# A change to a kernel

A Trainium2 kernel in raw Bass. Each change is traced through the code before it is run; then its result is given, and at the end why.

## The inputs

From the reference program:

~~~python
D_MODEL = 1024
BATCH = 1
SEQ = 1024
DEPTH = 1
DEC_BATCH = 1
DEC_SEQ = 32
PAST_LEN = 512
CHUNK = 64
EPS = 1e-6
GLA_HEADS = 4
GLA_DK = D_MODEL // 8
GLA_DV = D_MODEL // 4
GLA_LOWRANK = 16
GLA_TAU = 16.0
GLA_BLOCK = 16
DIFF_HEADS = 8
DIFF_HD = D_MODEL // (2 * DIFF_HEADS)
DIFF_VD = 2 * DIFF_HD
ROPE_THETA = 10000.0
Q_BLOCK = 128
PEER_HEADS = 8
PEER_NKEYS = 128
PEER_NEXPERTS = PEER_NKEYS * PEER_NKEYS
PEER_DKEY = 256
PEER_TOPK = 16
PEER_BLOCK = 256
GLA_QK_W = GLA_HEADS * GLA_DK
GLA_V_W = GLA_HEADS * GLA_DV
DIFF_QK_W = DIFF_HEADS * 2 * DIFF_HD
DIFF_V_W = DIFF_HEADS * DIFF_VD
IN_SIZES = (GLA_QK_W, GLA_QK_W, GLA_V_W, GLA_V_W, GLA_LOWRANK, DIFF_QK_W, DIFF_QK_W, DIFF_V_W, 2 * D_MODEL)
IN_WIDTH = 2 * GLA_QK_W + 2 * GLA_V_W + GLA_LOWRANK + 2 * DIFF_QK_W + DIFF_V_W + 2 * D_MODEL
kernel_name = 'hybrid_gla_diffattn_peer_stream_step'
F32 = jnp.float32
~~~

The reference program's inputs, by name, type and shape:

~~~text
x_prompt: float32 [1, 1024, 1024]
x_sample: float32 [1, 32, 1024]
c_prompt: float32 [1, 1024]
c_sample: float32 [1, 1024]
cache_k: float32 [1, 1, 512, 8, 128]
cache_v: float32 [1, 1, 512, 8, 128]
state_gla: float32 [1, 1, 4, 128, 256]
norm1_gain: float32 [1, 1024]
norm2_gain: float32 [1, 1024]
w_mod: float32 [1, 1024, 6144]
b_mod: float32 [1, 6144]
w_in: float32 [1, 1024, 8208]
w_alpha: float32 [1, 16, 512]
b_alpha: float32 [1, 512]
gla_gain: float32 [1, 256]
w_gla_out: float32 [1, 1024, 1024]
q_gain: float32 [1, 2, 64]
k_gain: float32 [1, 2, 64]
lam_q1: float32 [1, 64]
lam_k1: float32 [1, 64]
lam_q2: float32 [1, 64]
lam_k2: float32 [1, 64]
diff_gain: float32 [1, 128]
w_diff_out: float32 [1, 1024, 1024]
w_out: float32 [1, 1024, 1024]
w_pq: float32 [1, 1024, 2048]
sub_keys1: float32 [1, 128, 128]
sub_keys2: float32 [1, 128, 128]
peer_u: float32 [1, 16384, 1024]
peer_v: float32 [1, 16384, 1024]
~~~

## The kernel

This version passes the check below. Parts that the changes do not touch are left out, as marked.

~~~python
import concourse.bass as bass
from concourse import mybir
from contextlib import ExitStack
F32 = mybir.dt.float32
U32 = mybir.dt.uint32
ACT = mybir.ActivationFunctionType
ALU = mybir.AluOpType
AX = mybir.AxisListType
D = 1024
P = 128
KC = D // P
SEQ, DEC = 1024, 32
# ... lines 13 to 21 left out
BANK = 512
CH = 256
# ... lines 24 to 32 left out
FIRST = [g[0] for g in GROUPS]
# ... lines 34 to 51 left out
CONSTS = (("ident", P), ("causal", P), ("gla_gain", GDV), ("qk_gain", 2 * P), ("cos", (NT + 1) * HD // 2), ("sin", (NT + 1) * HD // 2),
          ("diff_gain", VD), ("w_low", KC * GLR), ("b_alpha", GH), ("sub", 2 * NKEY), ("lam", 4 * HD), ("stack", T),
# ... lines 54 to 77 left out
def weight_order(g):
# ... lines 79 to 90 left out
    for m in range(4):
        names += [("ga", m), ("go", m), ("gb", m), ("do", m)]
# ... lines 93 to 207 left out
def attend_costs(g):
    units, plan = ATTEND[g][:2]
    out = []
    for p in plan:
        c = 1.0
        if p["score"] is not None:
            keys = key_count(GROUPS[g][units[p["score"]][1]])
            c += 0.8 + 0.0035 * keys if keys <= BANK else 0.005 * keys
# ... lines 216 to 276 left out
        before = [("weigh", b - 1)] if b else []
# ... lines 278 to 286 left out
def trunk(nc, d):
# ... lines 288 to 291 left out
    def take(key, among):
        b = among[turn[0] % len(among)]
        turn[0] += 1
        sessions[key] = (b, counts[b])
        counts[b] += 1
        return sessions[key]
    used = []
    with ExitStack() as ctx:
# ... lines 300 to 309 left out
        at, consts = 0, {}
        for name, size in CONSTS:
            consts[name] = cst[:, at:at + size]
            at += size
        ident, causal, gla_gain = consts["ident"], consts["causal"], consts["gla_gain"]
        gains = consts["qk_gain"].rearrange("p (a c) -> p a c", a=2)
        cos, sin = (consts[n].rearrange("p (t c) -> p t c", c=HD // 2) for n in ("cos", "sin"))
        diff_gain, wl = consts["diff_gain"], consts["w_low"].rearrange("p (k c) -> p k c", k=KC)
        ba, subT = consts["b_alpha"], consts["sub"].rearrange("p (i n) -> p i n", i=2)
        lamv = consts["lam"].rearrange("p (a c) -> p a c", a=4)
        stack, half, iota = consts["stack"], consts["half"].rearrange("p (c t) -> p c t", c=2), consts["iota"]
# ... lines 321 to 326 left out
        W = [sb(f"w{i}", [P, KC * CH]) for i in range(NW)]
# ... lines 328 to 338 left out
        vst = area(2048, VBUF * CH, VBUF)
        rsq, rxa, rxb = area(7936, CH), area(9216, CH), area(9472, CH)
        ry, tab = area(9728, 6 * CH, 3, 2), area(11264, 2 * 2 * P, 2, 2)
# ... lines 342 to 348 left out
        prob, mixT = area(6144, 4 * SEQ, 2, 2), area(10240, 2 * BANK, 2)
# ... lines 350 to 379 left out
        partial = sb("rt_partial", [P, BANK])
# ... lines 381 to 383 left out
        mbias = ring[RING - 1][:, 0:6 * CH].rearrange("p (m c) -> p m c", c=CH)
        mrow = ring[RING - 1][:, 6 * CH:8 * CH].rearrange("p (m c) -> p m c", c=CH)
        mgain = ring[RING - 2][:, 0:2 * CH].rearrange("p (m c) -> p m c", c=CH)
        k_first = ring[RING - 3][:, 0:D].rearrange("p (h t) -> p h t", h=DH)
        v_first = ring[RING - 3][:, D:2 * D].rearrange("p (h c) -> p h c", h=DH)
        pair = [ctx.enter_context(nc.psum_tensor(f"pair{m}", [P, 2 * BANK], F32)) for m in range(2)]
        single = [ctx.enter_context(nc.psum_tensor(f"bank{b}", [P, BANK], F32)) for b in (4, 5)]
        bank = [pair[b // 2][:, b % 2 * BANK:(b % 2 + 1) * BANK] for b in range(4)] + [s[:] for s in single]
        acc = [ctx.enter_context(nc.psum_tensor(f"rt_acc{u}", [P, BANK], F32)) for u in range(2)]
        ALL = list(range(6))
        const_in, filled, act_step, dve_step = sem("const_in"), sem("filled"), sem("act_step"), sem("dve_step")
        w_in = [sem(f"w_in{i}") for i in range(NW)]
        bank_made = [sem(f"bank_made{b}") for b in range(6)]
        bank_free = [sem(f"bank_free{b}") for b in range(6)]
        bias_in, c_in, c_ready, md_part, md_row = sems("md", "bias_in c_in c_ready part row")
        late_made, late_free, kv_first = sem("md_late_made"), sem("md_late_free"), sem("at_first_in")
        md_out = [sem(f"md_out{i}") for i in range(2)]
        lam_ready, lam_exp, lam_done = sems("lam", "ready exp done")
        x_in = [sem(f"n_x_in{i}") for i in range(2)]
        n_squared, n_rstd, n_scaled = sems("n", "squared rstd scaled")
        rp_squared, rp_summed, rp_rstd, rp_summit, rp_scaled = sems("rp", "squared summed rstd rotated scaled")
        kr_out = [sem(f"rp_kr_out{i}") for i in range(3)]
        kt_out = [sem(f"rp_kt_out{i}") for i in range(KBUF)]
        v_out = [sem(f"dv_out{i}") for i in range(VBUF)]
        la_logged, la_ready = sems("la", "logged ready")
        gl_blocked, gl_decays, gl_keyed, gl_squared, gl_rstd, gl_tanh, gl_gated = sems(
            "gl", "blocked decays keyed squared rstd tanh gated")
        st_in, st_out = sems("st", "in out")
        at_scored, at_maxed, at_exped = ([sem(f"at_{n}{m}") for m in range(2)] for n in ("scored", "maxed", "exped"))
        at_mixed, at_turned, at_copied, at_applied, at_rescaled, at_summed, at_rooted, at_gained = sems(
            "at", "mixed turned copied applied rescaled summed rooted gained")
        mg_tanh, mg_done = sems("mg", "tanh done")
        x1_in, gate_in, scale_in, shift_in = sems("mx", "x1_in gate_in scale_in shift_in")
        mx_squared, mx_rstd, mx_shifted, x1_out = sems("mx", "squared rstd shifted x1_out")
        h2_out = [sem(f"mx_h2_out{i}") for i in range(2)]
        gate2_in, idx_ready, shifted, exped, prob_ready = sems("rt", "gate2_in idx_ready shifted exped prob_ready")
        dotted, gelued, weighted, added, copied, folded, gated2, y_ready = sems(
            "rt", "dotted gelued weighted added copied folded gated2 y_ready")
        rt_step = sem("rt_step")
        idx_in, prob_in, tokens_in, rows_in, y_out = ([sem(f"rt_{n}{u}") for u in range(2)]
                                                      for n in ("idx_in", "prob_in", "tokens_in", "rows_in", "y_out"))
        spread = sem("rt_spread")
        slot_in = [sem(f"rt_slot_in{s}", True) for s in range(RING)]
        block = ctx.enter_context(nc.Block())
        def places(g):
            return [(ti, t, ti * P, width(t)) for ti, t in enumerate(GROUPS[g])]
        def gla_units(g, last):
            return [(ti, t, ti * P, width(t), j) for ti, t in enumerate(GROUPS[g]) if (t == NT) == bool(last) for j in range(2)]
        def gla_base(g, p, last):
            n = len(GROUPS[g])
            return 4 * FIRST[g] + p * 2 * n + (len(gla_units(g, 0)) if last else 0)
        def y_place(kind, g, i):
            return g * 8 + (0 if kind == "dk" else 4) + i
        def rows_stored(j):
            return sum(len(GROUPS[i // 8]) for i in range(j % 3, j + 1, 3) if i % 8 < 4)
        def values_stored(g, i):
            return (4 * (FIRST[g] + len(GROUPS[g])) + VBUF - 1 - i) // VBUF
        def scale_of(g):
            return scale2 if NT in GROUPS[g] else gate1[:, 1, :]
        def sig_of(u):
            return sig[:, u // 4 % 2, u % 2, :]
        kv_done = []
        for g in range(NG):
            last = {}
            for k, row in enumerate(ATTEND[g][1]):
                if row["score"] is not None:
                    last[kv_load_of(g, row["score"])] = k
                if row["apply"] is not None:
                    m = kv_load_of(g, row["apply"][0]) + kv_lag(g)
                    last[m] = max(k, last.get(m, k))
            kv_done.append({k: [m for m in sorted(last) if last[m] == k] for k in set(last.values())})
        session_of, last_turn, out_session = {}, {}, {}
        for g in range(NG):
            for row in ATTEND[g][1]:
                out_session.update({(g, h): s for h, s in row["out"]})
                if row["turn"] is not None:
                    x, first, last, G, s = row["turn"]
                    session_of[G] = s
                    last_turn[g, x] = (G, s)
        @block.tensor
        def _(pe):
            pe.wait_ge(const_in, 32)
            pe.wait_ge(filled, FILLS)
            def weights(name):
# ... lines 468 to 473 stand in the diff
                if late:
                    dst, n = acc[part_ % 2], part_ - 2
                    if u == 0 and part_ > 3:
                        pe.wait_ge(late_free, part_ - 3)
                elif u == 0:
                    b, n = take(("mod", part_), ALL)
                    pe.wait_ge(bank_free[b], n)
                    pe.wait_ge(c_ready, 1)
                if not late:
                    b, n = sessions["mod", part_]
                    dst = bank[b]
                for kk in range(2):
                    for q in range(4):
                        mm = nc.tensor.matmul(dst[q * 32:(q + 1) * 32, 0:CH], c_pad[:, 2 * u + kk, :],
                                              wt[:, (kk * 4 + q) * CH:(kk * 4 + q + 1) * CH],
                                              start=(u == 0 and kk == 0), stop=(u == 3 and kk == 1))
                if u == 3 and late:
                    mm.then_inc(late_made, 1)
                    released[0, "mod", part_, u] = (late_made, n + 1)
                elif u == 3:
                    mm.then_inc(bank_made[b], 1)
                    released[0, "mod", part_, u] = (bank_made[b], n + 1)
                else:
                    mm.then_inc(md_part, 1)
                    released[0, "mod", part_, u] = (md_part, part_ * 3 + u + 1)
            def modcol(part_):
                b, n = take(("modcol", part_), ALL)
                pe.wait_ge(bank_free[b], n)
                pe.wait_ge(md_row, part_ + 1)
                for j in range(2):
                    tr = nc.tensor.transpose(bank[b][:, j * P:(j + 1) * P], mrow[:, part_, j * P:(j + 1) * P], ident)
                tr.then_inc(bank_made[b], 1)
            def norm(g, k):
                if not 0 <= k - 1 < len(GROUPS[g]):
                    return
                ti, t, c0, n = places(g)[k - 1]
                pe.wait_ge(n_scaled, t + 1)
                for i in range(2):
                    b, before = take(("n", t, i), ALL)
                    pe.wait_ge(bank_free[b], before)
                    for kk in range(4):
                        c = (4 * i + kk) * P
                        tr = nc.tensor.transpose(bank[b][:, kk * P:kk * P + n], nx[0:n, t % 2, c:c + P], ident[0:n, 0:n])
                    tr.then_inc(bank_made[b], 1)
            def tokens(key, wt, ti, src, among):
                c0, n = ti * P, width(GROUPS[key[1]][ti])
                b, before = take(key, among)
                pe.wait_ge(bank_free[b], before)
                for k in range(KC):
                    mm = nc.tensor.matmul(bank[b][0:n, 0:CH], src[:, k, c0:c0 + n], wt[:, k * CH:(k + 1) * CH],
                                          start=(k == 0), stop=(k == KC - 1))
                mm.then_inc(bank_made[b], 1)
                return bank_made[b], before + 1
            def channels(key, wt, j, src):
                n = columns(key[1])
                b, before = take(key, ALL)
                pe.wait_ge(bank_free[b], before)
                for k in range(KC):
                    mm = nc.tensor.matmul(bank[b][:, 0:n], wt[:, k * CH + j * P:k * CH + (j + 1) * P], src[:, k, 0:n],
                                          start=(k == 0), stop=(k == KC - 1))
                mm.then_inc(bank_made[b], 1)
                return bank_made[b], before + 1
            def rotary(kind, g, n):
                nt = len(GROUPS[g])
                among = ALL
                if kind == "dk" and n == 0:
                    for t in GROUPS[g]:
                        for i in range(2):
                            b, before = sessions["n", t, i]
                            pe.wait_ge(bank_free[b], before + 1)
                if n < 4 * nt:
                    i, ti = n // nt, n % nt
                    at_end = tokens((kind, g, i, ti), weights((g, kind, i)), ti, hT, among)
                    released[g, kind, i] = at_end
                if n >= 4 and (n - 4) % nt == nt - 1 and (n - 4) // nt < 4:
                    i = (n - 4) // nt
                    j3 = y_place(kind, g, i)
                    pe.wait_ge(rp_scaled, j3 + 1)
                    for j in range(2):
                        b, before = take((kind + "T", g, i, j), among)
                        pe.wait_ge(bank_free[b], before)
                        for ti, t, c0, m in places(g):
                            tr = nc.tensor.transpose(bank[b][:, c0:c0 + m], ry[0:m, j3 % 3, ti, j * P:(j + 1) * P], ident[0:m, 0:m])
                        tr.then_inc(bank_made[b], 1)
            def dv(g, n):
                nt = len(GROUPS[g])
                if n < 4 * nt:
                    i, ti = n // nt, n % nt
                    released[g, "dv", i] = tokens(("dv", g, i, ti), weights((g, "dv", i)), ti, hT, ALL)
            def gla_qk(kind, g, p, j):
                released[g, kind, p] = channels((kind, g, p, j), weights((g, kind, p)), j, hT)
            def la(g, p, j):
                n = columns(g)
                if j == 0:
                    if p == 1:
                        return
                    b, before = take(("low", g), ALL)
                    pe.wait_ge(bank_free[b], before)
                    for k in range(KC):
                        mm = nc.tensor.matmul(bank[b][0:GLR, 0:n], wl[:, k, :], hT[:, k, 0:n], start=(k == 0), stop=(k == KC - 1))
                    mm.then_inc(bank_made[b], 1)
                    return
                b, before = sessions["low", g]
                pe.wait_ge(bank_free[b], before + 1)
                h = 2 * p + j - 1
                b, before = take(("la", g, p, j - 1), ALL)
                pe.wait_ge(bank_free[b], before)
                nc.tensor.matmul(bank[b][:, 0:n], wa[:, h * GDK:(h + 1) * GDK], lowT[0:GLR, 0:n],
                                 start=True, stop=True).then_inc(bank_made[b], 1)
            def gla_v(g, p, i):
                nt = len(GROUPS[g])
                if i < 2 * nt:
                    j, ti = i // nt, i % nt
                    released[g, "gv", 2 * p + j] = tokens(("gv", g, p, j, ti), weights((g, "gv", 2 * p + j)), ti, hT, ALL)
            def gla(g, p, last, k):
                units, base = gla_units(g, last), gla_base(g, p, last)
                if 0 <= k - 2 < len(units):
# ... lines 591 to 596 stand in the diff
                    pe.wait_ge(bank_free[b], before + 1)
                    if x >= 2:
                        b, before = sessions["kv", g, p, units[x - 2][1], units[x - 2][4]]
                        pe.wait_ge(bank_free[b], before + 1)
# ... lines 601 to 608 stand in the diff
                    pe.wait_ge(bank_free[b], before + 1)
                    b, before = take(("kv", g, p, t, j), [3])
                    pe.wait_ge(bank_free[b], before)
                    nc.tensor.matmul(bank[b][:, 0:GDV], k_tok[0:n, x % 2, :], v, start=True, stop=True).then_inc(bank_made[b], 1)
                if 0 <= k - 1 < len(units):
                    x = k - 1
# ... lines 615 to 620 stand in the diff
                                              e_blk[:, x % 2, i * GBLK:(i + 1) * GBLK], start=True, stop=True)
                    mm.then_inc(bank_made[b], 1)
                    b, before = take(("kt", g, p, t, j), [1])
                    pe.wait_ge(bank_free[b], before)
                    nc.tensor.transpose(bank[b][0:n, 0:P], e_end[:, x % 2, 0:n], ident).then_inc(bank_made[b], 1)
            def gla_gate(g, p, i):
                nt = len(GROUPS[g])
                if i < 2 * nt:
                    j, ti = i // nt, i % nt
                    released[g, "gr", 2 * p + j] = tokens(("gr", g, p, j, ti), weights((g, "gr", 2 * p + j)), ti, hT, ALL)
                if nt <= i - 2 < 2 * nt:
                    ti, t, c0, n = places(g)[i - 2 - nt]
                    pe.wait_ge(gl_gated, 4 * FIRST[g] + p * 2 * nt + i - 1)
                    b, before = take(("oT", g, p, ti), ALL)
                    pe.wait_ge(bank_free[b], before)
                    for c in range(4):
                        tr = nc.tensor.transpose(bank[b][:, c * P:c * P + n], gv[0:n, ti, c * P:(c + 1) * P], ident[0:n, 0:n])
                    tr.then_inc(bank_made[b], 1)
            def attend(g, k):
                units, plan = ATTEND[g][:2]
                row, base = plan[k], 8 * FIRST[g]
                nt = len(GROUPS[g])
                if k == 0:
                    for b in range(6):
                        pe.wait_ge(bank_free[b], counts[b])
                for h, s in row["out"]:
                    pe.wait_ge(at_gained, g * DH + h + 1)
                    pe.wait_ge(at_copied, s)
                    for ti, t, c0, n in places(g):
                        tr = nc.tensor.transpose(bank[4][:, c0:c0 + n], aout[0:n, (h * nt) % (6 // nt * nt) + ti, :], ident[0:n, 0:n])
                    tr.then_inc(at_turned, 1)
                if row["turn"] is not None:
# ... lines 653 to 660 stand in the diff
                    tr.then_inc(at_turned, 1)
                if row["score"] is not None:
                    x = row["score"]
                    h, ti = units[x]
                    t, c0 = GROUPS[g][ti], ti * P
                    n, nk = width(t), key_count(t)
                    if g == 0:
                        pe.wait_ge(kv_first, 32)
                        keys_of = k_first[:, h, :]
                    else:
                        slot = (g, "kv", kv_load_of(g, x))
                        keys_of = weights(slot)
                    wide = nk > BANK or (x > 0 and key_count(GROUPS[g][units[x - 1][1]]) > BANK)
                    o = BANK * (x % 2) if nk <= BANK else 0
                    if x == 0:
                        b, before = sessions["dqT", g, 3, 1]
                        pe.wait_ge(bank_free[b], before + 1)
                    for m in range(2):
                        rows = slice(m * HD, (m + 1) * HD)
                        pe.wait_ge(at_exped[m], base + max(0, x if wide else x - 1))
                        for c in range(0, nk, BANK):
                            w = min(BANK, nk - c)
                            mm = nc.tensor.matmul(pair[m][0:n, o + c:o + c + w], qd[rows, h, c0:c0 + n], keys_of[rows, c:c + w],
                                                  start=True, stop=True)
                            if c + w == nk:
                                mm.then_inc(at_scored[m], 1)
                    if g > 0:
                        released[slot] = (at_scored[1], base + x + 1)
                if row["apply"] is not None:
                    x, first, last, G = row["apply"]
                    h, ti = units[x]
                    t = GROUPS[g][ti]
                    n, tiles = width(t), key_tiles(t)
                    if g == 0:
                        v = v_first[:, h:h + 1, :]
# ... lines 696 to 704 stand in the diff
                    mm.then_inc(at_applied, 1)
                    if g > 0:
                        released[slot] = (at_applied, G + 1)
            def merge(g, i):
                if i == 32:
                    return
                m, src, j = i // 8, i // 2 % 4, i % 2
                if i == 0:
                    pe.wait_ge(at_copied, ATTEND[g][3])
                    pe.wait_ge(at_rescaled, 8 * FIRST[g] + len(ATTEND[g][0]))
                    for p in range(2):
                        for ti in range(len(GROUPS[g])):
                            b, before = sessions["oT", g, p, ti]
                            pe.wait_ge(bank_free[b], before + 1)
                name = ("ga", "go", "gb", "do")[src]
                released[g, name, m] = channels(("mg", g, i), weights((g, name, m)), j, (hT, oaT, hT, qd)[src])
            def mix(g, i):
                nt = len(GROUPS[g])
                if i == 0:
                    pe.wait_ge(mg_done, 8 * (g + 1))
                if i < 4 * nt:
                    c, ti = i // nt, i % nt
                    released[g, "wo", c] = tokens(("mo", g, c, ti), weights((g, "wo", c)), ti, mT, ALL)
            def shift(g, k):
                if not 0 <= k - 2 < len(GROUPS[g]):
                    return
                ti, t, c0, n = places(g)[k - 2]
                pe.wait_ge(mx_shifted, t + 1)
                for i in range(2):
                    b, before = take(("h2T", t, i), ALL)
                    pe.wait_ge(bank_free[b], before)
                    for kk in range(4):
                        c = (4 * i + kk) * P
                        tr = nc.tensor.transpose(bank[b][:, kk * P:kk * P + n], h2b[t % 2][0:n, c:c + P], ident[0:n, 0:n])
                    tr.then_inc(bank_made[b], 1)
            def keys(g, h, i):
                if h == 0 and i == 0:
                    for t in GROUPS[g]:
                        for j in range(2):
                            b, before = sessions["h2T", t, j]
                            pe.wait_ge(bank_free[b], before + 1)
                if h < PH:
                    released[g, "pq", h] = channels(("kq", g, h, i), weights((g, "pq", h)), i, h2T)
                if 0 < h <= PH and i == 1:
                    for j in range(2):
                        b, before = sessions["kq", g, h - 1, j]
                        pe.wait_ge(bank_free[b], before + 1)
                    b, before = take(("ks", g, h - 1), ALL)
                    pe.wait_ge(bank_free[b], before)
                    for ti, t, c0, n in places(g):
                        for j in range(2):
                            c = ti * CH + j * P
                            mm = nc.tensor.matmul(bank[b][0:n, c:c + P], qc[:, (h - 1) % 2, j, c0:c0 + n], subT[:, j, :],
                                                  start=True, stop=True)
                    mm.then_inc(bank_made[b], 1)
            def weigh(b):
                u, q = b // NB, b % NB
                if q == 0 and u >= 2:
                    pe.wait_ge(gated2, u - 1)
                pe.wait_ge(weighted, b + 1)
                for i in range(B):
                    slot = ring[(b * B + i) % RING]
                    for c in range(2):
                        a = 2 * i + c
                        mm = nc.tensor.matmul(acc[u % 2][a * T:(a + 1) * T, :], diag[b % 2][:, i, :],
                                              slot[:, D + c * BANK:D + (c + 1) * BANK], start=(q == 0), stop=(q == NB - 1))
                mm.then_inc(added, 1)
                if q == 2 and u > 0:
                    fold(u - 1)
            def fold(u):
                pe.wait_ge(copied, u + 1)
                for a in range(COPIES):
                    mm = nc.tensor.matmul(acc[u % 2][a * T:(a + 1) * T, 0:QC], half[:, a // 2, :],
                                          partial[:, (a % 2) * QC:(a % 2 + 1) * QC], start=True, stop=True)
                mm.then_inc(folded, 1)
            stages = {"mod": mod, "modcol": modcol, "norm": norm, "dv": dv, "la": la, "gv": gla_v, "gla": gla, "gr": gla_gate,
                      "at": attend, "merge": merge, "mix": mix, "shift": shift, "keys": keys, "weigh": weigh}
            for kind, *args in order("tensor"):
                if kind in ("dk", "dq"):
                    rotary(kind, *args)
# ... lines 785 to 789 left out
        def finished(item):
# ... lines 791 to 803 left out
            if kind == "merge":
                return [(a[0], ("ga", "go", "gb", "do")[a[1] // 2 % 4], a[1] // 8)] if a[1] < 32 and a[1] % 2 == 1 else []
# ... lines 806 to 812 left out
        def _(act):
# ... lines 814 to 851 left out
            def rotary(kind, g, tick):
                nt, first = len(GROUPS[g]), 8 * FIRST[g] + (0 if kind == "dk" else 4 * len(GROUPS[g]))
                u = tick - 1
                if 0 <= u < 4 * nt:
# ... lines 856 to 859 left out
                    nc.scalar.activation(rsq[0:n, :], bank[b][0:n, 0:CH], ACT.Square, scale=HD ** -0.5).then_inc(rp_squared, 1)
# ... lines 861 to 880 left out
            def dv(g, tick):
                nt, u = len(GROUPS[g]), tick - 1
                if 0 <= u < 4 * nt:
# ... lines 884 to 888 left out
                    nc.scalar.activation(vst[0:n, v % VBUF, :], bank[b][0:n, 0:CH], ACT.Copy).then_inc(bank_free[b], 1)
# ... lines 890 to 938 left out
            def gla(g, p, last, k):
                units, base = gla_units(g, last), gla_base(g, p, last)
# ... lines 941 to 946 left out
                if k < len(units):
# ... lines 948 to 954 left out
                    act.wait_ge(gl_blocked, base + k + 1)
# ... lines 956 to 969 left out
                if 0 <= k - 3 < len(units):
# ... lines 971 to 973 left out
                    b, before = sessions["go", g, p, t, j]
                    act.wait_ge(bank_made[b], before + 1)
                    act.wait_ge(gl_squared, base + x)
                    nc.scalar.activation(gsq[0:n, :], bank[b][0:n, 0:GDV], ACT.Square, scale=GDV ** -0.5,
                                         accum_out=gms[0:n, c:c + 1]).then_inc(gl_squared, 1)
                    if c == 1:
                        act.wait_ge(gl_squared, base + x + 1)
# ... lines 981 to 997 left out
            def attend(g, k):
                units, plan = ATTEND[g][:2]
                row, base, nt = plan[k], 8 * FIRST[g], len(GROUPS[g])
                for h, s in row["out"]:
                    act.wait_ge(at_turned, s + 1)
                    nc.scalar.activation(qd[:, h, 0:columns(g)], bank[4][:, 0:columns(g)], ACT.Copy).then_inc(at_copied, 1)
                for h in row["root"]:
                    c = h % (6 // nt) * nt
                    act.wait_ge(at_summed, base + (h + 1) * nt)
                    settle(nc.scalar.activation(aln[:, c:c + nt], ams[:, c:c + nt], ACT.Ln, bias=eps[:], scale=1.0 / VD))
                    nc.scalar.activation(arstd[:, c:c + nt], aln[:, c:c + nt], ACT.Exp, scale=-0.5).then_inc(at_rooted, 1)
                for x in row["exp"]:
                    t = GROUPS[g][units[x][1]]
                    n, nk = width(t), key_count(t)
                    o = BANK * (x % 2) if nk <= BANK else 0
                    if x >= 2:
                        act.wait_ge(at_turned, last_turn[g, x - 2][1] + 1)
                    for m in range(2):
                        act.wait_ge(at_maxed[m], base + x + 1)
# ... lines 1017 to 1019 left out
                if row["turn"] is not None:
                    x, first, last, G, s = row["turn"]
# ... lines 1022 to 1025 left out
                    act.wait_ge(at_applied, max(0, G - 1))
                    nc.scalar.activation(mixT[0:w, G % 2, 0:m * P].rearrange("p (j t) -> p j t", j=m)[:, :, 0:n],
                                         bank[4][0:w, 0:m * P].rearrange("p (j t) -> p j t", j=m)[:, :, 0:n],
                                         ACT.Copy).then_inc(at_copied, 1)
# ... lines 1030 to 1100 left out
        def _(dve):
# ... lines 1102 to 1117 left out
            def modrow(part_):
# ... lines 1119 to 1126 left out
                if part_ > 1:
                    dve.wait_ge(late_made, part_ - 1)
                    nc.vector.tensor_tensor(mrow[:, i, :], acc[i][:, 0:CH], mbias[:, part_, :], ALU.add).then_inc(late_free, 1)
                    dve.wait_ge(late_free, part_ - 1)
                else:
                    b, before = sessions["mod", part_]
                    dve.wait_ge(bank_made[b], before + 1)
                    nc.vector.tensor_tensor(mrow[:, i, :], bank[b][:, 0:CH], mbias[:, part_, :], ALU.add).then_inc(bank_free[b], 1)
# ... lines 1135 to 1167 left out
            def rotary(kind, g, tick):
# ... lines 1169 to 1182 left out
                if 0 <= u < 4 * nt:
# ... lines 1184 to 1193 left out
                    nc.vector.tensor_tensor(rxa[0:n, :].rearrange("p (h c) -> p h c", h=2),
                                            bank[b][0:n, 0:CH].rearrange("p (h c) -> p h c", h=2), own, ALU.mult)
                    src = bank[b][0:n, 0:CH].rearrange("p (h m e c) -> p h m e c", h=2, m=2, e=2)
# ... lines 1197 to 1235 left out
            def gla(g, p, last, k):
                units, base = gla_units(g, last), gla_base(g, p, last)
# ... lines 1238 to 1246 left out
                if k < len(units):
                    ti, t, c0, n, j = units[k]
                    c = k % 2
                    if k >= 2:
                        dve.wait_ge(gl_decays, base + k - 1)
# ... lines 1252 to 1257 left out
                for x in range(k - 5, k - 3) if k % 2 == 1 and 0 <= k - 5 < len(units) else ():
                    ti, t, c0, n, j = units[x]
                    b, before = sessions["go", g, p, t, j]
                    dve.wait_ge(gl_rstd, base + x + 1)
# ... lines 1262 to 1276 left out
                if 0 <= k - 1 < len(units):
# ... lines 1278 to 1281 left out
                    dve.wait_ge(gl_decays, base + x + 1)
                    if x >= 2:
                        b, before = sessions["go", g, p, units[x - 2][1], units[x - 2][4]]
# ... lines 1285 to 1291 left out
            def gla_gate(g, p, i):
                nt, u = len(GROUPS[g]), i - 1
                if 0 <= u < 2 * nt:
                    ti, t, c0, n = places(g)[u % nt]
                    j = u // nt
                    b, before = sessions["go", g, p, t, j]
# ... lines 1298 to 1305 left out
            def attend(g, k):
                units, plan = ATTEND[g][:2]
                row, base, nt = plan[k], 8 * FIRST[g], len(GROUPS[g])
                slots = 6 // nt
                for x in row["rescale"]:
                    h, ti = units[x]
                    n, c = width(GROUPS[g][ti]), h % slots * nt + ti
                    if h >= slots:
                        dve.wait_ge(at_copied, out_session[g, h - slots] + 1)
# ... lines 1315 to 1317 left out
                    dve.wait_ge(at_rescaled, base + x + 1)
                    dve.wait_ge(at_summed, base + x)
# ... lines 1320 to 1328 left out
                for x in row["combine"]:
                    t = GROUPS[g][units[x][1]]
                    n, nk, c = width(t), key_count(t), x % 2
                    dve.wait_ge(at_exped[0], base + x + 1)
                    dve.wait_ge(at_exped[1], base + x + 1)
# ... lines 1334 to 1338 left out
                if row["score"] is not None:
# ... lines 1340 to 1342 left out
                    o = BANK * (x % 2) if nk <= BANK else 0
                    for m in range(2):
                        dve.wait_ge(at_scored[m], base + x + 1)
# ... lines 1346 to 1369 left out
            def mix(g, i):
# ... lines 1371 to 1373 left out
                c, cols = u // nt, slice(u // nt * CH, (u // nt + 1) * CH)
# ... lines 1375 to 1380 left out
                settle(nc.vector.tensor_tensor(bank[b][0:n, 0:CH], bank[b][0:n, 0:CH], gate1[0:n, stream(t), cols], ALU.mult))
                nc.vector.tensor_tensor(x1[0:n, ti, cols], bank[b][0:n, 0:CH], x1[0:n, ti, cols], ALU.add).then_inc(bank_free[b], 1)
# ... lines 1383 to 1399 left out
            def keys(g, h, i):
# ... lines 1401 to 1405 left out
                for ti, t, c0, n in places(g):
                    cp = nc.vector.tensor_copy(sc[t % 2][0:n, 2 * hh:2 * hh + 2, :],
                                               bank[b][0:n, ti * CH:(ti + 1) * CH].rearrange("p (j n) -> p j n", j=2))
# ... lines 1409 to 1541 left out
        def _(sp):
# ... lines 1543 to 1582 left out
            sp.dma_start(cst[:], d["consts"]).then_inc(const_in, 16)
# ... lines 1584 to 1587 left out
            for q in range(4):
                sp.dma_start(mbias[q * 32:q * 32 + 2, :, :], d["b_mod"][0].rearrange("(m q c) -> q m c", q=4, c=CH)[q:q + 1]
                             .to_broadcast([2, 6, CH])).then_inc(bias_in, 16)
                for i, name in enumerate(("norm1_gain", "norm2_gain")):
                    sp.dma_start(mgain[q * 32:q * 32 + 2, i, :], d[name][0:1, q * CH:(q + 1) * CH].to_broadcast([2, CH])).then_inc(bias_in, 16)
            def modrow(part_):
# ... lines 1594 to 1596 left out
                for q in range(4):
                    c = (part_ - 2) * D + q * CH
                    sp.dma_start(d["mod"][:, c:c + CH], mrow[q * 32:q * 32 + 2, part_ % 2, :]).then_inc(md_out[part_ % 2], 16)
# ... lines 1600 to 1659 left out
            def merge(g, i):
                if i == 2:
                    sp.wait_ge(at_copied, ATTEND[g][3])
# ... lines 1663 to 1758 left out
def _unit(i, name):
    import numpy as np
    kind, n = name[0], name[1]
    if kind == "mod":
        rows = i["w_mod"][0].reshape(P, KC, 6, 4, CH)
        return np.ascontiguousarray(rows[:, 2 * name[2]:2 * name[2] + 2, n]).reshape(P, KC * CH)
    first = {"gq": 0, "gk": GH * GDK, "gv": 2 * GH * GDK, "gr": 2 * GH * GDK + GH * GDV, "dq": W_D, "dk": W_D + D, "dv": W_D + 2 * D,
             "ga": W_GATE, "gb": W_GATE + D, "go": 0, "do": 0, "wo": 0, "pq": 0}[kind] + n * CH
    full = i[{"go": "w_gla_out", "do": "w_diff_out", "wo": "w_out", "pq": "w_pq"}.get(kind, "w_in")][0]
    return np.ascontiguousarray(full[:, first:first + CH].reshape(KC, P, CH).transpose(1, 0, 2)).reshape(P, KC * CH)
def _inputs(inputs):
# ... lines 1770 to 1788 left out
    parts = {"ident": np.eye(P), "causal": np.triu(np.ones((P, P))), "gla_gain": rows(i["gla_gain"]),
             "qk_gain": rows(np.stack([i["q_gain"].reshape(-1), i["k_gain"].reshape(-1)])), "cos": tiles(np.cos(ang)), "sin": tiles(np.sin(ang)),
             "diff_gain": rows(i["diff_gain"]), "w_low": low, "b_alpha": i["b_alpha"][0].reshape(GH, P).T,
             "sub": np.concatenate([i["sub_keys1"][0].T, i["sub_keys2"][0].T], axis=1),
             "lam": rows(np.stack([i[n][0] for n in ("lam_q1", "lam_k1", "lam_q2", "lam_k2")])),
             "stack": np.tile(np.eye(DEC), (P // DEC, 1)), "half": half.reshape(P, -1), "iota": rows(np.arange(TOPK))}
    out["consts"] = np.ascontiguousarray(np.concatenate([parts[n].astype(np.float32) for n, _ in CONSTS], axis=1))
# ... lines 1796 to 1812 left out
~~~

## The check

Each version is built for the chip and then run in the instruction-level simulator with its race detector on. The run must end, and the outputs must be finite and agree with the reference within bounds. A version can fail by a data race, a semaphore race, a deadlock, NaN or inf, wrong values, a read of memory that it has not written, or a refusal by the build. The simulator fills memory that was never written with NaN and refuses most reads of bytes that still belong to an earlier tile.

## Change 1, to the kernel above

~~~diff
--- before.py
+++ after.py
@@ -468,6 +468,8 @@
                 j = WPOS[name]
                 pe.wait_ge(w_in[j % NW], 16 * load_count(j))
                 return W[j % NW]
+            def keep_awake(b):
+                nc.tensor.matmul(bank[b][:, 0:CH], ident, consts["sub"], start=True, stop=True)
             def mod(part_, u):
                 wt = weights((0, "mod", part_, u))
                 late = part_ > 1
@@ -591,6 +593,9 @@
                     x = k - 2
                     ti, t, c0, n, j = units[x]
                     s = state[:, 2 * p + j, :]
+                    bo, before_o = take(("go", g, p, t, j), [(2, 5, 4)[(base + x) % 3]])
+                    pe.wait_ge(bank_free[bo], before_o)
+                    keep_awake(bo)
                     b, before = sessions["attn", g, p, t, j]
                     pe.wait_ge(bank_free[b], before + 1)
                     b, before = sessions["gv", g, p, j, ti]
@@ -601,8 +606,6 @@
                     if x < 2 and t == NT:
                         pe.wait_ge(st_in, 16 * (p + 1))
                     v = gv[0:n, ti, j * GDV:(j + 1) * GDV]
-                    bo, before = take(("go", g, p, t, j), [(2, 5, 4)[(base + x) % 3]])
-                    pe.wait_ge(bank_free[bo], before)
                     nc.tensor.matmul(bank[bo][0:n, 0:GDV], attn[0:n, x % 2, 0:n], v, start=True, stop=False)
                     nc.tensor.matmul(bank[bo][0:n, 0:GDV], q_cum[:, x % 2, 0:n], s, start=False, stop=True).then_inc(bank_made[bo], 1)
                     b, before = sessions["kt", g, p, t, j]
@@ -615,6 +618,7 @@
                     ti, t, c0, n, j = units[x]
                     b, before = take(("attn", g, p, t, j), [0])
                     pe.wait_ge(bank_free[b], before)
+                    keep_awake(b)
                     pe.wait_ge(gl_keyed, base + x + 1)
                     for i in range(n // GBLK):
                         mm = nc.tensor.matmul(bank[b][0:n, i * GBLK:(i + 1) * GBLK], k_blk[:, i, 0:n],
@@ -653,8 +657,9 @@
                     x, first, last, G, s = row["turn"]
                     t = GROUPS[g][units[x][1]]
                     n = width(t)
+                    pe.wait_ge(at_copied, s)
+                    keep_awake(4)
                     pe.wait_ge(at_mixed, base + x + 1)
-                    pe.wait_ge(at_copied, s)
                     for kt, w in key_tiles(t)[first:first + 4]:
                         tr = nc.tensor.transpose(bank[4][0:w, (kt - first) * P:(kt - first) * P + n],
                                                  prob[0:n, x % 2, 0, kt * P:kt * P + w], ident[0:n, 0:n])
@@ -696,9 +701,10 @@
                     else:
                         slot = (g, "kv", kv_load_of(g, x) + kv_lag(g))
                         v = weights(slot)[:, D:].rearrange("p (t c) -> p t c", c=VD)
-                    pe.wait_ge(at_copied, session_of[G] + 1)
                     if first == 0:
                         pe.wait_ge(at_rescaled, base + x)
+                        keep_awake(5)
+                    pe.wait_ge(at_copied, session_of[G] + 1)
                     for kt, w in tiles[first:first + 4]:
                         mm = nc.tensor.matmul(bank[5][0:n, 0:VD], mixT[0:w, G % 2, (kt - first) * P:(kt - first) * P + n], v[0:w, kt, :],
                                               start=(kt == 0), stop=(kt == len(tiles) - 1))
~~~

### Trace

1. Hunks, in order.
- `keep_awake(b)`: a new fp32 matmul `ident.T @ consts["sub"]` into `bank[b][:, 0:CH]`, `start=True, stop=True`, no increment.
- `gla`, stage k-2: the `take` of "go" (bank 2, 5 or 4) and its `bank_free[bo]` wait move up, followed by `keep_awake(bo)`.
- The old take and wait are removed.
- `gla`, stage k-1: `keep_awake(b)` on bank 0 after `bank_free[0]`.
- `attend` turn: `at_copied >= s` moves ahead of `at_mixed`, with `keep_awake(4)` between.
- `attend` apply: `at_rescaled` and `keep_awake(5)` at `first == 0`, then `at_copied >= session_of[G] + 1`.

2. Operands. `ident` is `cst` [128,128]. `sub` has `2 * NKEY` columns; `_inputs` joins two key tables of 128 keys, so 256 = CH. The output is [128,256] fp32, 1 KiB, inside one bank. Both inputs come from `sp.dma_start(cst[:], d["consts"]).then_inc(const_in, 16)`, and PE starts with `pe.wait_ge(const_in, 32)`. They are written SBUF operands, legal for TensorE.

3. Do the dummy values survive? They fill columns 0:256 on all 128 partitions. The Trainium skill, "PSUM — Partial Sum Buffer", states that a first matmul clears the bank's written-bits on its quadrants and overwrites, and that matmuls complete in program order.
- "go": the `start=True` matmul overwrites `[0:n, 0:GDV]`, the second adds; ACT reads `bank[b][0:n, 0:GDV]`.
- Bank 0: each block matmul has `start=True`.
- Bank 4: the transposes overwrite `[0:w, ...+n]`, and ACT reads `bank[4][0:w, 0:m * P]...[:, :, 0:n]`. Where a last key tile is shorter, leftover rows held stale finite data before and hold finite `sub` values now; PE reads `mixT[0:w]` per tile only.
- Bank 5: `keep_awake(5)` runs only at `first == 0`, just before `start=(kt == 0)`. Later chunks with `first > 0` get no dummy, so no open sum is reset.
No real result is polluted.

4. Does moving the `take` change bank numbering? It advances `turn[0]` and `counts[b]`. Between the new and old places there are only `sessions` lookups, no take, so the order stays go, kv, attn, kt. The name `before_o` keeps `before` free for the lookups. With base+x = 0, 1, 2, 3 the banks are 2, 5, 4, 2 as before.

5. Are the gla dummies ordered after the previous reader? Each follows `pe.wait_ge(bank_free[...], before)`, the wait that hands the bank to PE. In the old code the real write also waited on `attn`, `gv`, `kv` frees and `gl_keyed`. Could a second reader of the previous session be covered only by those? For "go", ACT reads the bank (`gl_squared`), and DVE at k-5..k-4 waits `gl_rstd`, which sits downstream of that ACT read. The line that increments `bank_free` for "go" and "attn" sessions is left out. The real write three units later waited on that free in any case.

6. Can the earlier wait deadlock? All waits between the two places were passed before the same real matmul anyway, and no PE increment lies between them. Reordering blocking waits with no increment in between leaves the wait graph the same. That also holds for both swaps in `attend`.

7. Bank 4 in `attend`. Sessions are numbered s; ACT increments `at_copied` on its bank 4 copy, for both "out" and "turn". `at_copied >= s` means sessions 0..s-1 were read. In a row with both, the "out" transposes of session s-1 come first, and the turn waits until their copy finishes before the dummy. For the first session of a group, `k == 0` waits `bank_free[b] >= counts[b]` on all six banks, which includes the last "go" in bank 4. ACT's next read waits `at_turned`, incremented by a transpose that completes after the dummy.

8. Bank 5. Who reads it? DVE's rescale; `at_rescaled >= base + x` covers units 0..x-1: for x=0, earlier groups plus the `k == 0` waits; for x=1, one more; for the last, all but itself. The dummy now precedes `at_copied`. Does that wait protect bank 5? It counts ACT copies from bank 4 into `mixT`/`qd`, so it guards the `mixT` read, which still follows it. After `dve.wait_ge(at_rescaled, base + x + 1)` DVE goes on toward `at_summed`; those operands are left out. A bank 5 read there would not be ordered by an ACT copy counter either, so removing that wait from in front of the first write loses nothing.

9. Neighbours. The dummy writes partitions beyond `n`, but every session owns the whole bank. The PE-to-PE overwrite of the same bytes without a semaphore is ordered by matmul completion order, transposes being matmuls per "TensorE: Matmul & The Clock Gate".

10. Weighing. No fault follows from the printed lines. The riskiest new access is `keep_awake(bo)`, ahead of the waits it used to follow, closed by `pe.wait_ge(bank_free[bo], before_o)`; next is `keep_awake(5)`, closed by `pe.wait_ge(at_rescaled, base + x)`. The version should pass.

Verdict before the run: it passes the check (chance of passing: 82 in 100).

### Result

The version passed the check. It also gave the right result on a Trainium2 chip.

## Why change 1 passed

A near version failed with a data race:

~~~text
PsumBankConflict: PSUM bank conflict (core 0): Activation READ(pair0) and the earlier PE WRITE(pair0) both use PSUM bank 1, partitions 0-31, and nothing orders them: the earlier instruction is PE instruction #216 and engine Activation is only synchronized with PE instructions through #215.
Prior Instruction I-338 :  PE Matmult out=[dt.float32@pair0_set+768:[[1024, 128], [1, 256]]] in=[dt.float32@cst_set+1604:[[2228, 128], [1, 256]], dt.float32@cst_set:[[2228, 128], [1, 128]]] start_tensor_calc=True stop_tensor_calc=True tile_size=(128, 128) tile_position=(0, 0) 
[cut]
~~~

From that version to this one (the hunks that bear on the fault; 5 others are left out):

~~~diff
--- before.py
+++ after.py
@@ -470,5 +470,5 @@
                 return W[j % NW]
             def keep_awake(b):
-                nc.tensor.matmul(bank[b][:, BANK - CH:BANK], ident, consts["sub"], start=True, stop=True)
+                nc.tensor.matmul(bank[b][:, 0:CH], ident, consts["sub"], start=True, stop=True)
             def mod(part_, u):
                 wt = weights((0, "mod", part_, u))
@@ -594,5 +594,7 @@
                     ti, t, c0, n, j = units[x]
                     s = state[:, 2 * p + j, :]
-                    keep_awake(1)
+                    bo, before_o = take(("go", g, p, t, j), [(2, 5, 4)[(base + x) % 3]])
+                    pe.wait_ge(bank_free[bo], before_o)
+                    keep_awake(bo)
                     b, before = sessions["attn", g, p, t, j]
                     pe.wait_ge(bank_free[b], before + 1)
@@ -619,6 +619,5 @@
                     b, before = take(("attn", g, p, t, j), [0])
                     pe.wait_ge(bank_free[b], before)
-                    if k >= 2:
-                        keep_awake(1)
+                    keep_awake(b)
                     pe.wait_ge(gl_keyed, base + x + 1)
                     for i in range(n // GBLK):
~~~

The risk is a dummy matmul that carries no increment and lands in a bank another engine may still be reading. Each `keep_awake` now follows the wait that hands that bank to PE: `pe.wait_ge(bank_free[bo], before_o)`, `pe.wait_ge(bank_free[b], before)` for bank 0, `pe.wait_ge(at_copied, s)` for bank 4, `pe.wait_ge(at_rescaled, base + x)` for bank 5. A real write follows on the same bank, and matmuls complete in program order, so its increment covers the dummy for the next reader.

The near version called `keep_awake(1)` twice in `gla`, writing `BANK - CH:BANK`. The call at the head of stage k-2 stood ahead of that stage's wait on `bank_free[1]` for the "kt" session; the `k >= 2` call came after that wait. In the message, I-338 writes `pair0_set+768`, 256 wide: 512 + 256, the upper half of bank 1. The "kt" transpose fills only `bank[b][0:n, 0:P]`, likely what Activation reads, in which case the columns are disjoint. The message names neither the reader's line nor which of the two calls; the printed waits point to the first call. #216 came after #215, the last PE instruction that Activation had waited for, likely that transpose's `bank_made` increment.

The rule comes from the Trainium skill, "PSUM — Partial Sum Buffer", and the message likewise names a bank and a quadrant as what the two share: two engines on one bank and quadrant collide even at different addresses. The "kt" transpose stands in the passing kernel too, protected by its own `pe.wait_ge(bank_free[b], before)`. The near version on a chip: not run.

The trace in hindsight. Steps 5, 7 and 8 decided it, matching each dummy to the wait that frees its bank. Step 5 is loose rather than false in "the real write also waited": its list "`attn`, `gv`, `kv` frees and `gl_keyed`" merges two writes; the "go" dummy now precedes the three frees (and `st_in`), and the bank 0 dummy precedes only `gl_keyed`. Step 5 rested on left-out `bank_free` increments, step 7 on ACT's left-out wait before its turn copy, step 8 on left-out DVE operands, step 2 on `NKEY` and step 3 on `GDV`, whose definitions are left out. The message confirms 256 columns for `sub`. The pass with the race detector settles that no late reader of those banks went unordered in the run.

To carry over. When a filler matmul with no increment is added to keep PE busy, check that it follows the wait that frees its whole PSUM bank and precedes a real write whose increment the next reader waits on; unused columns of a bank being read are not free.
